# A change to a kernel

A Trainium2 kernel in Tile. Each change is traced through the code before it is run; then its result is given, and at the end why.

## The inputs

From the reference program:

~~~python
D_MODEL = 2048
BATCH = 1
SEQ = 256
DEPTH = 2
GRID_W = 64
CTX_LEN = 256
HEAD_DIM = 128
A_HEADS = D_MODEL // (2 * HEAD_DIM)
A_HALF = HEAD_DIM // 2
B_HEADS = D_MODEL // (2 * HEAD_DIM)
B_KV_HEADS = 2
B_GROUP = B_HEADS // B_KV_HEADS
WINDOW = 128
BLOCK = 128
ROPE_BASE = 10000.0
D_MIX = (A_HEADS + B_HEADS) * HEAD_DIM
Q_COLS = (A_HEADS + B_HEADS) * HEAD_DIM
KV_COLS = 2 * A_HEADS * HEAD_DIM + 2 * B_KV_HEADS * HEAD_DIM
KV_SPLITS = [A_HEADS * HEAD_DIM, 2 * A_HEADS * HEAD_DIM, 2 * A_HEADS * HEAD_DIM + B_KV_HEADS * HEAD_DIM]
IN_ATTN = Q_COLS + KV_COLS
HY_ORDER = 2
HY_EMB = 33
HY_FILTER_W = 64
HY_SHORT = 3
HY_DECAY_TARGET = 1e-2
HY_MAX_DECAY_PCT = 0.3
HY_MIN_DECAY_PCT = 1.5
D_FF = 5632
FFN_CONV = 3
EPS = 1e-6
NEG = -1e30
kernel_name = 'hybrid_diffattn_swa_hyena_dit'
~~~

The reference program's inputs, by name, type and shape:

~~~text
x: float32 [1, 256, 2048]
c: float32 [1, 2048]
ctx: float32 [1, 256, 2048]
c_ctx: float32 [2048]
ada_w: float32 [2, 2048, 12288]
ada_b: float32 [2, 12288]
norm1_g: float32 [2, 2048]
norm2_g: float32 [2, 2048]
attn_w_in: float32 [1, 2048, 4608]
attn_w_out: float32 [1, 2048, 2048]
a_q_g: float32 [1, 64]
a_k_g: float32 [1, 64]
a_lam_q1: float32 [1, 64]
a_lam_k1: float32 [1, 64]
a_lam_q2: float32 [1, 64]
a_lam_k2: float32 [1, 64]
a_sub_g: float32 [1, 128]
b_q_g: float32 [1, 128]
b_k_g: float32 [1, 128]
b_sink: float32 [1, 8]
hy_w_in: float32 [1, 2048, 6144]
hy_b_in: float32 [1, 6144]
hy_sconv_w: float32 [1, 3, 6144]
hy_sconv_b: float32 [1, 6144]
hy_f_w0: float32 [1, 33, 64]
hy_f_b0: float32 [1, 64]
hy_f_w1: float32 [1, 64, 64]
hy_f_b1: float32 [1, 64]
hy_f_w2: float32 [1, 64, 64]
hy_f_b2: float32 [1, 64]
hy_f_freq: float32 [1, 64]
hy_f_w3: float32 [1, 64, 8192]
hy_d: float32 [1, 2, 2048]
hy_w_out: float32 [1, 2048, 2048]
ffn_w_gate: float32 [2, 2048, 5632]
ffn_w_val: float32 [2, 2048, 5632]
ffn_conv_w: float32 [2, 3, 5632]
ffn_conv_b: float32 [2, 5632]
ffn_w_down: float32 [2, 5632, 2048]
~~~

## The kernel

This version passes the check below. Parts that the changes do not touch are left out, as marked.

~~~python
import math
from collections import deque
from contextlib import ExitStack, nullcontext
import numpy as np
import concourse.bass as bass
import concourse.tile as tile
from concourse import mybir
from concourse.masks import make_identity
from concourse._compat import with_exitstack
F32 = mybir.dt.float32
F32R = mybir.dt.float32r
I32 = mybir.dt.int32
AF = mybir.ActivationFunctionType
ALU = mybir.AluOpType
AX = mybir.AxisListType
P = 128
D = 2048
T = 256
KT = D // P
NF = 5632
NFT = NF // P
NCH = NF // 512
GRID_W = 64
EPS = 1e-6
NEG = -1e30
QC = 2048
HEMB = 33
HW = 64
COLS = {}
def _col_layout():
    off = 0
    for name, n in (
        ("s", 2 * KT), ("ada_b", 2 * 96), ("n1", 2 * KT), ("n2", 2 * KT), ("hb", 48), ("hsw", 3 * 48),
        ("hsb", 48), ("hd", 2 * KT), ("cw", 2 * 3 * NFT), ("cb", 2 * NFT), ("subg", 1),
        ("fb", 3), ("freq", 1),
    ):
        COLS[name] = (off, n)
        off += n
    return off
NCOLS = _col_layout()
ROWS = {}
def _row_layout():
    off = 0
    for name, n in (("ga", 2 * 64), ("gb", 2 * 128), ("lam", 4 * 64), ("sink", 8)):
        ROWS[name] = (off, n)
        off += n
    return off
NROWS = _row_layout()
ADA_LATER = [(0, 2), (0, 3), (0, 4), (0, 5)] + [(1, j) for j in range(6)]
def _cols(v):
    v = np.asarray(v)
    return v.reshape(v.shape[:-1] + (-1, P)).transpose((v.ndim,) + tuple(range(v.ndim))).reshape(P, -1)
def _twice(v):
    return np.concatenate([v, v], axis=0)
def host_layout(i):
    a = {k: np.asarray(v) for k, v in i.items()}
    def tr(x):
        return np.ascontiguousarray(x[0].T.reshape(KT, P, T).transpose(1, 0, 2))
# ... lines 59 to 67 left out
    def blocks(w):
        w = w.reshape(w.shape[:-2] + (w.shape[-2] // 256, 2, P, w.shape[-1] // 512, 512))
        n = w.ndim - 5
        return w.transpose(tuple(range(n)) + (n, n + 3, n + 2, n + 1, n + 4))
# ... lines 72 to 88 left out
def constants():
    f32 = np.float32
    L = T
    def rope(dim):
        rows = L // GRID_W
        row = np.repeat(np.arange(rows, dtype=f32), GRID_W)
        col = np.tile(np.arange(GRID_W, dtype=f32), rows)
        n_f = dim // 4
        inv = (f32(10000.0) ** (-np.arange(n_f, dtype=f32) / f32(n_f))).astype(f32)
        ang = np.stack([row[:, None] * inv, col[:, None] * inv], axis=1).astype(np.float64)
        c, s = np.cos(ang), np.sin(ang)
        cc = np.stack([c, c], axis=2).reshape(L, dim)
        ss = np.stack([s, -s], axis=2).reshape(L, dim)
        return [v.reshape(2, P, dim).transpose(1, 0, 2).reshape(P, 2 * dim) for v in (cc, ss)]
# ... lines 103 to 132 left out
TAB = {"ca": 0, "sa": 128, "cb": 256, "sb": 512, "mask": 768}
MAGIC = 12582912.0
C1 = 6.28125
_r2 = 2.0 * math.pi - C1
C2 = float(np.float32(np.round(_r2 * 2.0**21) / 2.0**21))
C3 = float(np.float32(2.0 * math.pi - C1 - C2))
PI_F = 3.1415925
START_RATE = 2.0, 1.4
Q_RATE = 5.0
O_RATE = 4.0
KV_ADA, Q_ADA, O_ADA, HY_ADA, HO_ADA = 1.9, 0.7, 0.8, 0.45, 0.6
F0_ADA, F1_ADA = (0.7, 0.6), (0.4, 0.2)
EV_RATE, FLY, LAG = 1.0, 6, 4
DCS = (0, 1), (2,), (3,)
GAP = 3, 5
FILL1, FILL2 = 2.0, 0.8
F_RATE, HY_RATE, HO_RATE = 0.3, 1.2, 2.0
@with_exitstack
def trunk_kernel(ctx, tc, out, xT, cT, cols, rows, f_w0, f_w12, f_w3, ada_w, ada_t, w_in, w_out, hw_in, hw_out,
                 wg, wv, wd, k_tab, k_fg, k_z, k_decay):
    nc = tc.nc
    V, A, PE, SP, G = nc.vector, nc.scalar, nc.tensor, nc.sync, nc.gpsimd
    NQ4, NS2, NRAW, NW, NAR = 24, 7, 6, 3, 6
    pool = ctx.enter_context(tc.tile_pool(name="pool", bufs=1))
    psum = ctx.enter_context(tc.tile_pool(name="psum", bufs=1, space=bass.MemoryType.PSUM))
    dram = ctx.enter_context(tc.tile_pool(name="dram", bufs=1, space=bass.MemoryType.DRAM))
    uid = [0]
    def nm(s):
        uid[0] += 1
        return f"{s}{uid[0]}"
    def q4(shape, dt=F32, name="q"):
        return pool.tile(shape, dt, tag="q4", bufs=NQ4, name=nm(name))
    def s2(shape, dt=F32, name="s"):
        return pool.tile(shape, dt, tag="s2", bufs=NS2, name=nm(name))
    def s1(shape, dt=F32, name="u"):
        return pool.tile(shape, dt, tag="s1", bufs=6, name=nm(name))
    def er(name):
        return pool.tile([P, 512], F32, tag="er", bufs=4, name=nm(name))
    def tiny(shape, name="t"):
        return pool.tile(shape, F32, tag="tiny", bufs=40, name=nm(name))
    def small(n):
        return pool.tile([P, n], F32, tag="small", bufs=4, name=nm("m")) if n > 8 else tiny([P, n])
    lab = ["x"]
    class Ring:
        def __init__(self, *banks):
            self.banks = banks
            self.i = 0
        def __call__(self):
            b = self.banks[self.i % len(self.banks)]
            self.i += 1
            return psum.tile([P, 512], F32, tag=f"bank{b}", bufs=1, name=nm(f"ps{b}_{lab[0]}_"))
        def four(self):
            return [self() for _ in range(4)]
    LO4, HI4 = Ring(0, 1, 2, 3), Ring(4, 5, 6, 7)
    def keep(shape, name, dt=F32):
        return pool.tile(shape, dt, tag=name, name=nm(name))
# ... lines 189 to 191 left out
    ident = keep([P, P], "ident")
    ones = keep([P, P], "ones")
    adaV = keep([P, 2, 6, KT], "adaV")
    cada = keep([P, 2, KT], "cada")
    invn = keep([P, 2, KT], "invn")
    SP.dma_start(cst, cols)
    def col(name, i=0, n=1):
        o, _ = COLS[name]
        return cst[:, o + i: o + i + n]
    def row(name, i=0, n=None):
        o, m = ROWS[name]
        return rw[:, o + i: o + i + (m if n is None else n)]
    V.memset(ones, 1.0)
    make_identity(nc, ident)
    class Bg:
        def __init__(self):
            self.q = deque()
            self.credit = 0.0
        def add(self, gen, name=None):
            self.q.append((gen, name))
        def step(self, rate):
            self.credit += rate
            while self.credit >= 1.0 and self.q:
                self.credit -= 1.0
                self.one()
            if not self.q:
                self.credit = 0.0
        def one(self):
            keep_ = lab[0]
            lab[0] = self.q[0][1] or "bg"
            try:
                next(self.q[0][0])
            except StopIteration:
                self.q.popleft()
            lab[0] = keep_
        def drain(self, name=None):
            while self.q and (name is None or any(n == name for _, n in self.q)):
                self.one()
    bg, ev_bg = Bg(), Bg()
    def need(*what):
        for lj in what:
            ada_bg.drain(lj)
    calm = [False]
    fill_bg, fill_rate = Bg(), [0.0]
    def drive(gen, rate, ada_rate=0.0):
        up = isinstance(ada_rate, tuple)
        for now in gen:
            if now == "down":
                up = False
                continue
            ada_bg.step(0.0 if calm[0] else ada_rate if not isinstance(ada_rate, tuple) else ada_rate[0] if up else ada_rate[1])
            ev_bg.step(EV_RATE)
            fill_bg.step(fill_rate[0])
            bg.step(rate)
    def wload(src, tag="raw"):
        raw = pool.tile([P, 2, 512], F32, tag=tag, bufs={"raw": NRAW, "araw": NAR}.get(tag, NW), name=nm(f"raw_{lab[0]}_"))
        SP.dma_start(raw, src)
        return raw
    def wsplit(raw):
        hi = pool.tile([P, 2, 512], F32R, tag="whi", bufs=NW, name=nm(f"whi_{lab[0]}_"))
        lo = pool.tile([P, 2, 512], F32R, tag="wlo", bufs=NW, name=nm(f"wlo_{lab[0]}_"))
        A.copy(hi, raw)
        V.tensor_tensor(lo, raw, hi, op=ALU.subtract)
        return hi, lo
    def products(terms):
        terms = list(terms)
        for p in range(3):
            for o, lh, ll, rh, rl, first, last in terms:
                PE.matmul(o, ll if p == 2 else lh, rl if p == 1 else rh, start=first and p == 0, stop=last and p == 2,
                          skip_group_check=True)
    def mm3(o, lh, ll, rh, rl, first, last, **kw):
        PE.matmul(o, lh, rh, start=first, stop=False, **kw)
        PE.matmul(o, lh, rl, start=False, stop=False, **kw)
        PE.matmul(o, ll, rh, start=False, stop=last, **kw)
    def turn(bank):
        for i in range(4):
            with tc.issue_after(last(PE)):
                PE.transpose(bank[:, i * P:(i + 1) * P], ident, ident)
    def split(hi, lo, src):
        A.copy(hi, src)
        V.tensor_tensor(lo, src, hi, op=ALU.subtract)
    def newton(y, v, n):
        t = small(n)
        V.tensor_scalar(t.bitcast(I32), v.bitcast(I32), 1, None, op0=ALU.logical_shift_right)
        V.tensor_scalar(y.bitcast(I32), t.bitcast(I32), -1, 0x5F1FFFF9, op0=ALU.mult, op1=ALU.add)
        V.tensor_tensor(t, y, y, op=ALU.mult)
        V.scalar_tensor_tensor(out=t, in0=t, scalar=-0.703952253, in1=v, op0=ALU.mult, op1=ALU.mult)
        V.scalar_tensor_tensor(out=y, in0=t, scalar=0.703952253 * 2.38924456, in1=y, op0=ALU.add, op1=ALU.mult)
        V.tensor_tensor(t, y, y, op=ALU.mult)
        V.tensor_tensor(t, t, v, op=ALU.mult)
        V.scalar_tensor_tensor(out=t, in0=t, scalar=-10.0 / 3.0, in1=t, op0=ALU.add, op1=ALU.mult)
        V.tensor_scalar(t, t, 0.375, 1.875, op0=ALU.mult, op1=ALU.add)
        V.tensor_tensor(y, y, t, op=ALU.mult)
    def rstd_of(accs, ps):
        pss = ps()
        n = len(accs)
        for tt in range(2):
            for i, a in enumerate(accs):
                PE.matmul(pss[:, tt: tt + 1], a[:, tt * P:(tt + 1) * P], ones[:, 0:1], start=i == 0, stop=i == n - 1)
        v = tiny([P, 2])
        V.tensor_scalar(v, pss[:, 0:2], 1.0 / D, EPS, op0=ALU.mult, op1=ALU.add)
        y = tiny([P, 2])
        newton(y, v, 2)
        pb = ps()
        dg = s2([P, T])
        for tt in range(2):
            V.tensor_scalar(dg[:, tt * P:(tt + 1) * P], ident, y[:, tt: tt + 1], None, op0=ALU.mult)
            PE.matmul(pb[:, tt * P:(tt + 1) * P], ones, dg[:, tt * P:(tt + 1) * P], start=True, stop=True)
        return pb[:, 0:T]
    def square_into(acc, x, first):
        if first:
            A.activation(acc, x, AF.Square)
        else:
            sq = s2([P, T])
            A.activation(sq, x, AF.Square)
            V.tensor_tensor(acc, acc, sq, op=ALU.add)
    class Normed:
        def __init__(self, xg, pb, gain, sh):
            self.a = (xg, pb, gain, sh)
            self.done = {}
        def get(self, g):
            if g not in self.done:
                xg, pb, gain, sh = self.a
                hi = q4([P, 4, T], F32R, "hhi")
                lo = q4([P, 4, T], F32R, "hlo")
                t = q4([P, 4, T], F32, "ht") if pb is not None else xg[g]
                for k in range(4):
                    kt = 4 * g + k
                    if pb is not None:
                        V.tensor_tensor(t[:, k], xg[g][:, k], pb, op=ALU.mult)
                    if g:
                        A.activation(t[:, k], t[:, k], AF.Identity, bias=sh[:, kt:kt + 1], scale=gain[:, kt:kt + 1])
                        A.copy(hi[:, k], t[:, k])
                    else:
                        A.activation(hi[:, k], t[:, k], AF.Identity, bias=sh[:, kt:kt + 1], scale=gain[:, kt:kt + 1])
                        V.tensor_scalar(t[:, k], t[:, k], gain[:, kt:kt + 1], sh[:, kt:kt + 1], op0=ALU.mult, op1=ALU.add)
                    V.tensor_tensor(lo[:, k], t[:, k], hi[:, k], op=ALU.subtract)
                self.done[g] = (hi, lo)
            return self.done[g]
        def all(self):
            return [self.get(g) for g in range(4)]
    sl = pool.tile([P, KT, 32], F32, tag="qs", bufs=2, name="sl")
# ... lines 334 to 336 left out
    A.activation(sg, cs2, AF.Exp, scale=-1.0)
    V.tensor_scalar(sg, sg, 1.0, None, op0=ALU.add)
# ... lines 339 to 341 left out
    V.tensor_copy(slat, sl[:, :, 0])
    def last(eng):
        return next(i for i in reversed(nc.cur_bb.bb.instructions) if i.engine == eng.engine)
    slB = keep([P, D], "slB")
    def spread_s(ps):
        for i in range(4):
            dg = s2([P, 512], F32, "dg")
            for k in range(4):
                A.activation(dg[:, k * P:(k + 1) * P], ident, AF.Copy, scale=slat[:, 4 * i + k:4 * i + k + 1])
            pb = ps()
            PE.matmul(pb, ones, dg, start=True, stop=True)
            A.copy(slB[:, i * 512:(i + 1) * 512], pb)
    class Ada:
        def __init__(self):
            self.todo, self.fly = deque(), deque()
            self.sums, self.done = {}, set()
            self.credit = 0.0
        def add(self, *what):
            for lj in what:
                self.todo.extend((lj, kt, h) for kt in range(KT) for h in range(2))
        def one(self):
            if self.todo:
                lj, kt, h = self.todo.popleft()
                raw = pool.tile([P, 1024], F32, tag="araw", bufs=NAR, name=nm("araw_ada_"))
                SP.dma_start(raw, ada_t[ADA_LATER.index(lj), kt, h])
                self.fly.append((raw, lj, kt, h))
                if len(self.fly) <= LAG:
                    return
            if self.fly:
                raw, lj, kt, h = self.fly.popleft()
                if lj not in self.sums:
                    self.sums[lj] = pool.tile([P, 2, KT], F32, tag="asum", bufs=2, name=nm("asum"))
                acc = self.sums[lj]
                with tc.issue_after(last(V)):
                    V.scalar_tensor_tensor(out=raw, in0=raw, scalar=1.0, in1=slB[:, h * 1024:(h + 1) * 1024],
                                           op0=ALU.mult, op1=ALU.mult, accum_out=acc[:, h, kt:kt + 1])
                if (kt, h) == (KT - 1, 1):
                    l, j = lj
                    V.tensor_tensor(acc[:, 0], acc[:, 0], acc[:, 1], op=ALU.add)
                    V.tensor_tensor(adaV[:, l, j], acc[:, 0], col("ada_b", l * 96 + j * KT, KT), op=ALU.add)
                    self.done.add(lj)
        def step(self, rate):
            self.credit += rate
            while self.credit >= 1.0 and (self.todo or self.fly):
                self.credit -= 1.0
                self.one()
            if not self.todo and not self.fly:
                self.credit = 0.0
        def drain(self, lj):
            while lj not in self.done:
                self.one()
    ada_bg = Ada()
    def gain_of(g, sc, name):
        a = pool.tile([P, KT], F32, tag="gain", bufs=2, name=nm(name))
        V.scalar_tensor_tensor(out=a, in0=sc, scalar=1.0, in1=g, op0=ALU.add, op1=ALU.mult)
        return a
    spec = [[dram.tile([P, 4, 512], F32, name=f"spec{o}{dc}") for dc in range(4)] for o in range(2)]
    def split_const(off, n, name, out=None):
        hi, lo = out or (q4([P, n], F32R, name + x) for x in "hl")
        for h in range(n // 512):
            t = s2([P, 512], F32, "fgt")
            c = slice(512 * h, 512 * h + 512)
            SP.dma_start(t, k_fg[:, off + 512 * h: off + 512 * h + 512])
            split(hi[:, c], lo[:, c], t)
        return hi, lo
    ftag = [LO4]
    layers = []
    def filter_net():
        zt = s2([HEMB, T])
        SP.dma_start(zt, k_z)
        w0 = s1([HEMB, HW])
        SP.dma_start(w0, f_w0)
        w12 = s2([HW, 4 * HW])
        SP.dma_start(w12[:, 0:2 * HW], f_w12)
        A.copy(w12[:, 2 * HW:3 * HW], w12[:, HW:2 * HW])
        yield
        a = zt
        for i in range(3):
            m = P if i == 2 else HW
            p = ftag[0]()
            PE.matmul(p[:m, :T], w0 if i == 0 else w12[:, 0:HW] if i == 1 else w12[:, HW:3 * HW], a, start=True, stop=True)
            u = s2([m, T])
            V.tensor_scalar(u, p[:m, :T], col("fb", i)[:m], col("freq")[:m], op0=ALU.add, op1=ALU.mult)
            k = s2([m, T])
            V.tensor_scalar(k, u, 1.0 / (2.0 * math.pi), MAGIC, op0=ALU.mult, op1=ALU.add)
            V.tensor_scalar(k, k, MAGIC, None, op0=ALU.subtract)
            for c in (C1, C2, C3):
                V.scalar_tensor_tensor(out=u, in0=k, scalar=-c, in1=u, op0=ALU.mult, op1=ALU.add)
            V.tensor_scalar(u, u, PI_F, -PI_F, op0=ALU.min, op1=ALU.max)
            a = s2([m, T])
            A.activation(a, u, AF.Sin)
            yield
        V.memset(a[HW:, 0:1], 0.0)
        for src in range(2):
            if src:
                V.tensor_scalar(a[HW:], a[HW:], -1.0, None, op0=ALU.mult)
            hi, lo = (keep([P, T], f"fa{n}{src}", F32R) for n in "hl")
            split(hi, lo, a)
            layers.append((hi, lo))
    def filters(dcs, spare=False):
        if not dcs:
            return
        fhl = q4([P, 1024], F32R, "fm")
        split_const(0, 512, "f", (fhl[:, 0:512], fhl[:, 512:1024]))
        fh, fl = (fhl[:, i * 512:(i + 1) * 512].rearrange("p (t f) -> p t f", t=2) for i in range(2))
        w3v = f_w3.rearrange("w (o d c) -> w o d c", o=2, d=2)
        late = []
        def finish():
            for dst, sums in late:
                V.reciprocal(dst, sums)
            late.clear()
        def samples(o, dc, w3, dec, hl):
            nn = []
            for tt in range(2):
                ab = []
                for i, (sh, sl_) in enumerate(layers):
                    p = ftag[0]()
                    t = slice(tt * P, (tt + 1) * P)
                    mm3(p, sh[:, t], sl_[:, t], w3[0][:, o], w3[1][:, o], True, True)
                    h = s2([P, 512], F32, "hf")
                    V.tensor_tensor(h, p, dec[:, tt], op=ALU.mult)
                    split(hl[2 * i][:, tt], hl[2 * i + 1][:, tt], h)
                    A.activation(h, h, AF.Abs)
                    ab.append(h)
                    finish()
                    yield
                V.tensor_tensor(ab[0], ab[0], ab[1], op=ALU.max)
                nn.append(ab[0])
            V.tensor_tensor(nn[0], nn[0], nn[1], op=ALU.add)
            pn = ftag[0]()
            for c in range(4):
                PE.matmul(pn[:, c:c + 1], nn[0][:, c * P:(c + 1) * P], ones[:, 0:1], start=True, stop=True)
            late.append((invn[:, o, dc * 4:dc * 4 + 4], pn[:, 0:4]))
        def spectra(o, dc, hl):
            for half in range(2):
                so = q4([P, 2, 512], F32, "spo")
                xh, xl = hl[2 * half], hl[2 * half + 1]
                c = slice(half * P, (half + 1) * P)
                pe, po = ftag[0](), ftag[0]()
                mm3(pe, fh[:, 0, c], fl[:, 0, c], xh[:, 0], xl[:, 0], True, True)
                mm3(po, fh[:, 1, c], fl[:, 1, c], xh[:, 1], xl[:, 1], True, True)
                e = s2([P, 512], F32, "se")
                A.activation(e, pe, AF.Copy, scale=1.0 / (2 * T))
                V.scalar_tensor_tensor(out=so[:, 0], in0=po, scalar=1.0 / (2 * T), in1=e, op0=ALU.mult, op1=ALU.add)
                V.scalar_tensor_tensor(out=so[:, 1], in0=po, scalar=(half * 2 - 1) / (2 * T), in1=e, op0=ALU.mult,
                                       op1=ALU.subtract if half else ALU.add)
                yield
                A.dma_start(spec[o][dc][:, 2 * half:2 * half + 2], so)
        before = []
        for dc in dcs:
            if spare:
                w3 = pool.tile([P, 2, 512], F32, tag="araw", bufs=NAR, name=nm("w3"))
                dec = pool.tile([P, 2, 512], F32, tag="araw", bufs=NAR, name=nm("dec"))
            else:
                w3, dec = (q4([P, 2, 512], F32, "w3") for _ in range(2))
            for d in range(2):
                SP.dma_start(w3[d * HW:(d + 1) * HW], w3v[:, :, d, dc * 512:(dc + 1) * 512])
            SP.dma_start(dec, k_decay[:, :, dc * 512:(dc + 1) * 512])
            w3s = [q4([P, 2, 512], F32R, "w3s") for _ in range(2)]
            split(*w3s, w3)
            yield
            for o in range(2):
                hl = [q4([P, 2, 512], F32R, "fhl") for _ in range(4)]
                yield from samples(o, dc, w3s, dec, hl)
                if spare and before:
                    yield from spectra(*before.pop())
                before.append((o, dc, hl))
        if not spare:
            fill_rate[0] = 0.0
        finish()
        for b in before:
            yield from spectra(*b)
    def load_x(src, name):
        g = []
        for i in range(4):
            t = q4([P, 4, T], F32, name)
            SP.dma_start(t, src[:, 4 * i:4 * i + 4])
            g.append(t)
        return g
    def stream_norm(src, res):
        xg = load_x(src, "x0")
        res.extend(xg)
        yield
        acc = None
        for g in range(4):
            sq = q4([P, 4, T], F32, "sq0")
            A.activation(sq, xg[g], AF.Square)
            if acc is None:
                acc = sq
            else:
                V.tensor_tensor(acc, acc, sq, op=ALU.add)
            yield
        pb = rstd_of([acc[:, k] for k in range(4)], ST)
        for g in range(4):
            for k in range(4):
                V.tensor_tensor(xg[g][:, k], xg[g][:, k], pb, op=ALU.mult)
            yield
    tabA = q4([P, 1024], F32, "tabA")
    tabB = q4([P, 1024], F32, "tabB")
    LAM_INIT = 0.8 - 0.6 * math.exp(0.0)
    mask = keep([P, 2, P], "mask")
    nlam = keep([P, 1], "lam")
    subg = keep([P, 1], "subg")
    def tA(i, tt):
        return tabA[:, (i * 2 + tt) * 64:(i * 2 + tt) * 64 + 64]
    def tB(i, tt):
        return tabB[:, (i * 2 + tt) * P:(i * 2 + tt) * P + P]
    def attn_tables():
        SP.dma_start(rw, rows[:, 0:NROWS - 8].broadcast_to([P, NROWS - 8]))
        SP.dma_start(sink, rows[:, NROWS - 8:NROWS].broadcast_to([P, 8]))
        raw = q4([P, 1024], F32, "tabs")
        SP.dma_start(raw, k_tab[:, 0:1024])
        ga, gb = row("ga"), row("gb")
        for i in range(4):
            for tt in range(2):
                o = (TAB["sa"] if i % 2 else TAB["ca"]) + tt * 64
                V.scalar_tensor_tensor(out=tA(i, tt), in0=raw[:, o:o + 64], scalar=0.125 if i < 2 else 1.0,
                                       in1=ga[:, i // 2 * 64:(i // 2 + 1) * 64], op0=ALU.mult, op1=ALU.mult)
                o = (TAB["sb"] if i % 2 else TAB["cb"]) + tt * P
                V.scalar_tensor_tensor(out=tB(i, tt), in0=raw[:, o:o + P], scalar=P ** -0.5 if i < 2 else 1.0,
                                       in1=gb[:, i // 2 * P:(i // 2 + 1) * P], op0=ALU.mult, op1=ALU.mult)
# ... lines 563 to 568 left out
        V.tensor_reduce(e, pr, axis=AX.X, op=ALU.add)
# ... lines 570 to 598 left out
        V.tensor_tensor(o3, x3, cg_.unsqueeze(1).broadcast_to([P, nh, n]), op=ALU.mult)
# ... lines 600 to 604 left out
    def in_proj(c0, banks, with_ctx):
        for hf in range(8):
            wh, wl = wsplit(wload(w_in[hf, c0 // 512]))
            terms = []
            for k2 in range(2):
                kt = hf * 2 + k2
                for b in range(len(banks)):
                    sh, sl_ = (hN if b < 2 else cN).get(kt // 4)
                    t = slice((b % 2) * P, (b % 2 + 1) * P)
                    terms.append((banks[b], sh[:, kt % 4, t], sl_[:, kt % 4, t], wh[:, k2], wl[:, k2], kt == 0, kt == KT - 1))
            products(terms)
            yield
# ... lines 617 to 620 left out
    def transposes(ps, o, n):
        p = ps()
        for i in range(n):
            PE.transpose(p[:, i * P:(i + 1) * P], o[:, i * P:(i + 1) * P], ident)
        return p[:, 0:n * P].rearrange("p (n t) -> p n t", t=P)
# ... lines 626 to 648 left out
    oT, left, seen, raw8, ss8 = {}, {}, {}, {}, {}
    US, UT = Ring(2, 3, 4, 5), Ring(6, 7)
    units = deque()
    def attn_unit(h, qt, qT, grp):
# ... lines 653 to 705 left out
        on = raw8[grp][:, n]
# ... lines 707 to 712 left out
        on, ss = raw8[grp], ss8[grp]
# ... lines 714 to 721 left out
        for hp in range(2):
# ... lines 723 to 727 left out
            yield
        left[grp] = 0
    def attn_pipe():
        fly = deque()
        while True:
            if units and len(fly) < FLY:
                fly.append(attn_unit(*units.popleft()))
            if not fly:
                if not sum(left.values()) and len(left) == 4:
                    return
                yield
            for g in list(fly):
                if next(g, StopIteration) is StopIteration:
                    fly.remove(g)
                else:
                    yield
# ... lines 744 to 747 left out
    AD, ST = Ring(4, 5), Ring(0, 1)
    ftag[0] = Ring(6, 7, 2, 3)
    g0, gc0 = (pool.tile([P, KT], F32, tag="gain", bufs=2, name=nm("g")) for _ in range(2))
    def ada_block(g):
        gs = slice(4 * g, 4 * g + 4)
        tags = ("raw", "whi", "raw", "wlo"), ("raw", "araw", "raw", "araw")
        for j in (1, 0):
            lab[0] = f"ada{j}{g}"
            pv = AD()
            for i in range(0, 8, 2):
                raws = [wload(ada_w[i + n, 4 * j + g], tags[g > 0][(i + n) % 4]) for n in range(2)]
                for q in range(4):
                    PE.matmul(pv[32 * q:32 * q + 32], sl[:, 2 * i + q], raws[q // 2][:, q % 2],
                              start=i == 0, stop=i == 6, tile_position=(0, 32 * q))
                yield
            st = s2([P, 512], F32, "adast")
            A.copy(st, pv)
            pt = AD()
            for b in range(4):
                PE.matmul(pt[:, 2 * b:2 * b + 2], st[:, b * P:(b + 1) * P], sel, start=True, stop=True)
            for s, dst in enumerate((adaV[:, 0, j, gs], cada[:, j, gs])):
                V.tensor_tensor(dst, pt[:, 0:8].rearrange("p (b s) -> p b s", s=2)[:, :, s], col("ada_b", j * KT + 4 * g, 4), op=ALU.add)
            if j == 1:
                for a, sc in ((g0, adaV[:, 0, 1, gs]), (gc0, cada[:, 1, gs])):
                    V.scalar_tensor_tensor(out=a[:, gs], in0=sc, scalar=1.0, in1=col("n1", 4 * g, 4), op0=ALU.add, op1=ALU.mult)
    bg.add(filter_net(), "filters")
    bg.add(filters(DCS[0], True), "filters")
    norm_bg = Bg()
    xg, cg = [], []
    norm_bg.add(stream_norm(xT, xg), "nx")
    norm_bg.add(stream_norm(cT, cg), "nc")
    hN = Normed(xg, None, g0, adaV[:, 0, 0])
    cN = Normed(cg, None, gc0, cada[:, 0])
    KV0 = QC
    kvs = (("kv", KV0 + 2048, 0), ("k", KV0, 0), ("k", KV0 + 512, 1), ("v", KV0 + 1024, 0), ("v", KV0 + 1536, 1))
    for _ in range(3):
        bg.one()
    norm_bg.one()
    for _ in range(3):
        bg.one()
    first = None
    for g in range(4):
        for i, _ in enumerate(ada_block(g)):
            bg.step(START_RATE[g > 0])
            norm_bg.step(2.5)
            if g and i in (4, 7):
                lab[0] = "kv0"
                next(first)
        if not g:
            norm_bg.drain()
            ftag[0] = Ring(6, 7)
            banks = LO4.four()
            first = in_proj(kvs[0][1], banks, True)
        hN.get(g)
        cN.get(g)
    lab[0] = "kv0"
    for _ in range(3):
        bg.step(1.0)
    for _ in first:
        bg.step(4.0)
    bg.drain()
    spread_s(HI4)
    ada_bg.add(*ADA_LATER)
    attn_tables()
    bg.add(evac_kv(kvs[0][0], banks, LO4, kvs[0][2]), "evkv0")
    for c, (kind, c0, grp) in enumerate(kvs):
        if c == 0:
            continue
        lab[0] = f"kv{c}"
        ring = LO4 if c % 2 == 0 else HI4
        banks = ring.four()
        drive(in_proj(c0, banks, True), 1.0, KV_ADA)
        bg.drain()
        bg.add(evac_kv(kind, banks, ring, grp), f"evkv{c}")
    def evac_q(kind, srcs, grp):
        og = grp + (0 if kind == "a" else 2)
        n = 64 if kind == "a" else P
        rs = yield from group_rstd(srcs, 512 // n, n)
        tab = tA if kind == "a" else tB
        for b in range(2):
            o = rope(srcs[b], rs[b], 512 // n, n, None, tab(0, b), tab(1, b))
            yield
            if b == 0:
                qT = q4([P, 4, T], F32, "qT")
            A.copy(qT[:, :, b * P:(b + 1) * P], transposes(UT, o, 4))
            yield
        left[og] = 8
        for i in range(4):
            for qt in range(2):
                units.append((og * 4 + i, qt, qT, og))
    QM = Ring(0, 1)
    for c, (kind, c0, grp) in enumerate((("a", 0, 0), ("a", 512, 1), ("b", 1024, 0), ("b", 1536, 1))):
        lab[0] = f"q{c}"
        banks = [QM() for _ in range(2)]
        drive(in_proj(c0, banks, False), Q_RATE, Q_ADA)
        srcs = []
        for b in banks:
            t = pool.tile([P, 512], F32, tag="qs", bufs=2, name=nm("qs"))
            A.copy(t, b)
            srcs.append(t)
        ev_bg.add(evac_q(kind, srcs, grp), f"evq{c}")
        if c == 0:
            bg.add(attn_pipe(), "attn")
    def proj_out(w, passes, xsplit, gate, xs, accs, hook=lambda half, left: None):
        acc = pool.tile([P, T], F32, tag="sqacc", bufs=2, name=nm("sqacc"))
        accs.append(acc)
        def evac(final, half, banks, ct):
            g = half * 8 + ct
            xt = xs[g // 4][:, g % 4]
            V.scalar_tensor_tensor(out=xt, in0=banks[ct // 2][:, (ct % 2) * T:(ct % 2 + 1) * T], scalar=gate[:, g:g + 1], in1=xt, op0=ALU.mult, op1=ALU.add)
            if final and g < 12:
                square_into(acc, xt, g == 0)
            elif final:
                accs.append(s2([P, T], F32, "sq"))
                A.activation(accs[-1], xt, AF.Square)
        def term(banks, ct, wh, wl, k2, xh, xl, k, first, last):
            c = ct % 4
            return (banks[ct // 2][:, (ct % 2) * T:(ct % 2 + 1) * T], wh[:, k2, c * P:(c + 1) * P], wl[:, k2, c * P:(c + 1) * P],
                    xh[:, k], xl[:, k], first, last)
        for p, (order, rings) in enumerate(passes):
            final = p == len(passes) - 1
            n = len(order)
            for half in range(2):
                lab[0] = f"proj{p}{half}"
                banks = rings[half].four()
                if n > 3:
                    turn(banks[0])
                for i, kg in enumerate(order):
                    calm[0] = final and half == 1 and i == n - 1
                    if final:
                        hook(half, n - 1 - i)
                    xh, xl = xsplit(kg)
                    src = lambda sub, j: w[kg * 2 + sub, half * 2 + j]
                    if i < n - 1:
                        for sub in range(2):
                            for j in range(2):
                                wh, wl = wsplit(wload(src(sub, j)))
                                products(term(banks, j * 4 + c, wh, wl, k2, xh, xl, sub * 2 + k2,
                                              i == 0 and sub * 2 + k2 == 0 and c % 2 == 0, False)
                                         for k2 in range(2) for c in range(4))
                                yield
                    else:
                        for j in range(2):
                            ws = [wsplit(wload(src(sub, j))) for sub in range(2)]
                            for c in range(4):
                                ct = j * 4 + c
                                products([term(banks, ct, *ws[k // 2], k % 2, xh, xl, k, n == 1 and k == 0 and ct % 2 == 0, k == 3)
                                          for k in range(4)])
                                if c % 2:
                                    with tc.high_priority() if final else nullcontext():
                                        evac(final, half, banks, ct - 1)
                                        evac(final, half, banks, ct)
                                    yield
    def ffn(l, hN, xs, accs, hook=lambda half, left: None):
        prod = [None] * NCH
        def evac(ch, banks):
            for c in range(4):
                ft = ch * 4 + c
                g, v = banks[c][:, 0:T], banks[c][:, T:2 * T]
                cw = lambda k: col("cw", (l * 3 + k) * NFT + ft)
                t = s2([P, T], F32, "fg")
                A.activation(t, g, AF.Identity, bias=col("cb", l * NFT + ft), scale=cw(1))
                V.scalar_tensor_tensor(out=t[:, 1:], in0=g[:, :T - 1], scalar=cw(0), in1=t[:, 1:], op0=ALU.mult, op1=ALU.add)
                V.scalar_tensor_tensor(out=t[:, :T - 1], in0=g[:, 1:], scalar=cw(2), in1=t[:, :T - 1], op0=ALU.mult, op1=ALU.add)
                A.activation(t, t, AF.Gelu_apprx_tanh)
                V.tensor_tensor(prod[ch][:, c], t, v, op=ALU.mult)
                yield
        for ch in range(NCH):
            lab[0] = f"ffn{l}.{ch}"
            ring = HI4 if ch % 2 == 0 else LO4
            banks = ring.four()
            if ch in (1, 2, 5):
                turn(banks[0])
            for hf in range(8):
                calm[0] = ch == 0 and hf < 2
                hh, hl = hN.get(hf // 2)
                for i, w in enumerate((wg, wv)):
                    wh, wl = wsplit(wload(w[l, hf, ch]))
                    products((banks[c][:, i * T:(i + 1) * T], wh[:, kt % 2, c * P:(c + 1) * P], wl[:, kt % 2, c * P:(c + 1) * P],
                              hh[:, kt % 4], hl[:, kt % 4], kt == 0 and i == 0, kt == KT - 1)
                             for kt in (hf * 2, hf * 2 + 1) for c in range(4))
                    yield
            bg.drain()
            prod[ch] = q4([P, 4, T], F32, "prod")
            bg.add(evac(ch, banks), f"evf{ch}")
        def xsplit(kg):
            if kg == NCH - 1:
                bg.drain()
            hi = q4([P, 4, T], F32R, "ph")
            lo = q4([P, 4, T], F32R, "pl")
            split(hi, lo, prod[kg])
            return hi, lo
        need((l, 5))
        yield "down"
        yield from proj_out(wd[l], [(list(range(NCH)), (LO4, HI4))], xsplit, adaV[:, l, 5], xs, accs, hook)
    OUT_PASSES = [([0, 1, 2], (LO4, LO4)), ([3], (LO4, HI4))]
    xs = load_x(xT, "xs")
    accs = []
    lab[0] = "out"
    US.banks, US.i = (4, 5), 0
    osp = {}
    def o_split(kg):
        while kg not in left:
            ev_bg.one()
        while left[kg]:
            bg.one()
        if kg not in osp:
            hi = q4([P, 4, T], F32R, "oh")
            lo = q4([P, 4, T], F32R, "ol")
            split(hi, lo, oT[kg])
            osp[kg] = (hi, lo)
        return osp[kg]
    def fill(dcs, at, rate):
        def hook(*now):
            ftag[0] = HI4 if now[0] == 0 else LO4
            if dcs and now == at:
                fill_bg.add(filters(dcs), "fill")
                fill_bg.one()
                fill_rate[0] = rate
        return hook
    def fill_steps(n):
        for _ in range(n):
            if fill_bg.q:
                with tc.issue_after(wait_for[0]):
                    fill_bg.one()
    wait_for = [None]
    def main_done():
        wait_for[0] = last(PE)
        fill_rate[0] = 0.0
    need((0, 2))
    drive(proj_out(w_out, OUT_PASSES, o_split, adaV[:, 0, 2], xs, accs, fill(DCS[1], (0, 0), FILL1)), O_RATE, O_ADA)
    need((0, 2), (0, 3), (0, 4))
    g2 = gain_of(col("n2", 0, KT), adaV[:, 0, 4], "g2")
    main_done()
    fill_steps(GAP[0])
    with tc.high_priority():
        hN = Normed(xs, rstd_of(accs, LO4), g2, adaV[:, 0, 3])
    fill_steps(GAP[1])
    with tc.high_priority():
        hN.get(0)
    fill_steps(40)
    accs = []
    drive(ffn(0, hN, xs, accs, fill(DCS[2], (1, 4), FILL2)), F_RATE, F0_ADA)
    need((1, 0), (1, 1))
    g1 = gain_of(col("n1", KT, KT), adaV[:, 1, 1], "g1")
    main_done()
    fill_steps(GAP[0])
    with tc.high_priority():
        hN = Normed(xs, rstd_of(accs, LO4), g1, adaV[:, 1, 0])
    fill_steps(GAP[1])
    with tc.high_priority():
        hN.get(0)
    fill_steps(40)
    xsp = dram.tile([P, KT, T], F32, name="xsp")
    for g in range(4):
        SP.dma_start(xsp[:, 4 * g:4 * g + 4], xs[g])
    dih, dil = split_const(512, 1024, "di")
    dh, dl, ih, il = dih[:, 0:512], dil[:, 0:512], dih[:, 512:1024], dil[:, 512:1024]
    zb = keep([P, 48], "zb")
    V.tensor_tensor(zb, col("hb", 0, 48), col("hsw", 48, 48), op=ALU.mult)
    V.tensor_tensor(zb, zb, col("hsb", 0, 48), op=ALU.add)
    zs = {}
    def hy_proj(dc, part):
        lab[0] = f"hy{dc}{part}"
        banks = [LO4() for _ in range(2)]
        c0 = part * D + dc * 512
        for hf in range(8):
            wh, wl = wsplit(wload(hw_in[hf, c0 // 512]))
            hh, hl = hN.get(hf // 2)
            products((banks[c // 2][:, (c % 2) * T:(c % 2 + 1) * T], wh[:, kt % 2, c * P:(c + 1) * P], wl[:, kt % 2, c * P:(c + 1) * P],
                      hh[:, kt % 4], hl[:, kt % 4], kt == 0 and c % 2 == 0, kt == KT - 1)
                     for kt in (hf * 2, hf * 2 + 1) for c in range(4))
            yield
        z = q4([P, 4, T], F32, f"z{part}")
        zs[dc, part] = z
        for c in range(4):
            ct = part * KT + dc * 4 + c
            u = s2([P, T], F32, "hu")
            b = banks[c // 2][:, (c % 2) * T:(c % 2 + 1) * T]
            sw = lambda k: col("hsw", k * 48 + ct)
            A.activation(u, b, AF.Identity, bias=col("hb", ct))
            A.activation(z[:, c], b, AF.Identity, bias=zb[:, ct:ct + 1], scale=sw(1))
            V.scalar_tensor_tensor(out=z[:, c, 1:], in0=u[:, :T - 1], scalar=sw(0), in1=z[:, c, 1:], op0=ALU.mult, op1=ALU.add)
            V.scalar_tensor_tensor(out=z[:, c, :T - 1], in0=u[:, 1:], scalar=sw(2), in1=z[:, c, :T - 1], op0=ALU.mult, op1=ALU.add)
    def hy_conv(dc, o, u, gate):
        sp = [q4([P, 2, 512], F32, "sp") for _ in range(2)]
        for i in range(2):
            SP.dma_start(sp[i], spec[o][dc][:, 2 * i:2 * i + 2])
        vh = q4([P, 2, 512], F32R, "vh")
        vl = q4([P, 2, 512], F32R, "vl")
        for i, op in enumerate((ALU.add, ALU.subtract)):
            e = s2([P, 4, P], F32, "fold")
            V.tensor_tensor(e, u[:, :, 0:P], u[:, :, T - 1:P - 1:-1], op=op)
            p = HI4()
            for c in range(4):
                PE.transpose(p[:, c * P:(c + 1) * P], e[:, c], ident)
            split(vh[:, i], vl[:, i], p)
            yield
        ys = []
# ... lines 1047 to 1097 left out
    h2s = {}
    def convs(dc):
        yield from hy_conv(dc, 0, zs[dc, 0], zs[dc, 1])
        yield from hy_conv(dc, 1, zs[dc, 1], zs[dc, 2])
        z = zs.pop((dc, 2))
        hi, lo = q4([P, 4, T], F32R, "h2h"), q4([P, 4, T], F32R, "h2l")
        for k in range(0, 4, 2):
            split(hi[:, k:k + 2], lo[:, k:k + 2], z[:, k:k + 2])
        h2s[dc] = hi, lo
    for dc in range(4):
# ... lines 1108 to 1111 left out
    def h2split(kg):
        while kg not in h2s:
            bg.one()
        return h2s[kg]
    xs = []
# ... lines 1117 to 1120 left out
    accs = []
# ... lines 1122 to 1126 left out
        hN = Normed(xs, rstd_of(accs, LO4), g2, adaV[:, 1, 3])
# ... lines 1128 to 1131 left out
_INS = ["xT", "cT", "cols", "rows", "f_w0", "f_w12", "f_w3", "ada_w", "ada_t", "w_in", "w_out", "hw_in", "hw_out",
        "wg", "wv", "wd", "k_tab", "k_fg", "k_z", "k_decay"]
def kernel(**inputs):
    import concourse.bacc as _bacc
    from concourse.bass_utils import run_bass_kernel_spmd as _run
    arrays = host_layout(inputs)
    nc = _bacc.Bacc("TRN2", target_bir_lowering=False, num_devices=1, dynamic_dma_scratch_size=1024)
    aps = {n: nc.dram_tensor(n, arrays[n].shape, mybir.dt.from_np(arrays[n].dtype), kind="ExternalInput").ap() for n in _INS}
    o = nc.dram_tensor("out", (P, KT, T), F32, kind="ExternalOutput").ap()
    with tile.TileContext(nc) as tc:
        trunk_kernel(tc, o, **aps)
    r = _run(nc, [{n: arrays[n] for n in _INS}], core_ids=[0])
    y = np.asarray(r.results[0]["out"])
    return np.ascontiguousarray(y.transpose(1, 0, 2).reshape(D, T).T).reshape(1, T, D)
~~~

## The check

Each version is built for the chip and then run in the instruction-level simulator with its race detector on. The run must end, and the outputs must be finite and agree with the reference within bounds. A version can fail by a data race, a semaphore race, a deadlock, NaN or inf, wrong values, a read of memory that it has not written, or a refusal by the build. The simulator fills memory that was never written with NaN and refuses most reads of bytes that still belong to an earlier tile. Tile gives a tile its slot at its first write; tiles of one tag take their slots in the order in which the code first writes them, while other ready work may be reordered; a deadlock over slots is found when the kernel is built.

## Change 1, to the kernel above

~~~diff
--- before.py
+++ after.py
@@ -143,16 +143,13 @@
 KV_ADA, Q_ADA, O_ADA, HY_ADA, HO_ADA = 1.9, 0.7, 0.8, 0.45, 0.6
 F0_ADA, F1_ADA = (0.7, 0.6), (0.4, 0.2)
 EV_RATE, FLY, LAG = 1.0, 6, 4
-DCS = (0, 1), (2,), (3,)
-GAP = 3, 5
-FILL1, FILL2 = 2.0, 0.8
 F_RATE, HY_RATE, HO_RATE = 0.3, 1.2, 2.0
 @with_exitstack
 def trunk_kernel(ctx, tc, out, xT, cT, cols, rows, f_w0, f_w12, f_w3, ada_w, ada_t, w_in, w_out, hw_in, hw_out,
                  wg, wv, wd, k_tab, k_fg, k_z, k_decay):
     nc = tc.nc
     V, A, PE, SP, G = nc.vector, nc.scalar, nc.tensor, nc.sync, nc.gpsimd
-    NQ4, NS2, NRAW, NW, NAR = 24, 7, 6, 3, 6
+    NQ4, NS2, NRAW, NW, NAR = 24, 11, 6, 3, 6
     pool = ctx.enter_context(tc.tile_pool(name="pool", bufs=1))
     psum = ctx.enter_context(tc.tile_pool(name="psum", bufs=1, space=bass.MemoryType.PSUM))
     dram = ctx.enter_context(tc.tile_pool(name="dram", bufs=1, space=bass.MemoryType.DRAM))
@@ -167,7 +164,7 @@
     def s1(shape, dt=F32, name="u"):
         return pool.tile(shape, dt, tag="s1", bufs=6, name=nm(name))
     def er(name):
-        return pool.tile([P, 512], F32, tag="er", bufs=4, name=nm(name))
+        return s2([P, 512], F32, name)
     def tiny(shape, name="t"):
         return pool.tile(shape, F32, tag="tiny", bufs=40, name=nm(name))
     def small(n):
@@ -232,7 +229,6 @@
         for lj in what:
             ada_bg.drain(lj)
     calm = [False]
-    fill_bg, fill_rate = Bg(), [0.0]
     def drive(gen, rate, ada_rate=0.0):
         up = isinstance(ada_rate, tuple)
         for now in gen:
@@ -241,7 +237,6 @@
                 continue
             ada_bg.step(0.0 if calm[0] else ada_rate if not isinstance(ada_rate, tuple) else ada_rate[0] if up else ada_rate[1])
             ev_bg.step(EV_RATE)
-            fill_bg.step(fill_rate[0])
             bg.step(rate)
     def wload(src, tag="raw"):
         raw = pool.tile([P, 2, 512], F32, tag=tag, bufs={"raw": NRAW, "araw": NAR}.get(tag, NW), name=nm(f"raw_{lab[0]}_"))
@@ -438,9 +433,7 @@
             hi, lo = (keep([P, T], f"fa{n}{src}", F32R) for n in "hl")
             split(hi, lo, a)
             layers.append((hi, lo))
-    def filters(dcs, spare=False):
-        if not dcs:
-            return
+    def filters(dcs):
         fhl = q4([P, 1024], F32R, "fm")
         split_const(0, 512, "f", (fhl[:, 0:512], fhl[:, 512:1024]))
         fh, fl = (fhl[:, i * 512:(i + 1) * 512].rearrange("p (t f) -> p t f", t=2) for i in range(2))
@@ -450,67 +443,65 @@
             for dst, sums in late:
                 V.reciprocal(dst, sums)
             late.clear()
-        def samples(o, dc, w3, dec, hl):
-            nn = []
+        mags = []
+        def samples(o, dc, i, w3, dec, hl):
+            sh, sl_ = layers[i]
             for tt in range(2):
-                ab = []
-                for i, (sh, sl_) in enumerate(layers):
-                    p = ftag[0]()
-                    t = slice(tt * P, (tt + 1) * P)
-                    mm3(p, sh[:, t], sl_[:, t], w3[0][:, o], w3[1][:, o], True, True)
-                    h = s2([P, 512], F32, "hf")
-                    V.tensor_tensor(h, p, dec[:, tt], op=ALU.mult)
-                    split(hl[2 * i][:, tt], hl[2 * i + 1][:, tt], h)
-                    A.activation(h, h, AF.Abs)
-                    ab.append(h)
-                    finish()
-                    yield
-                V.tensor_tensor(ab[0], ab[0], ab[1], op=ALU.max)
-                nn.append(ab[0])
-            V.tensor_tensor(nn[0], nn[0], nn[1], op=ALU.add)
+                p = ftag[0]()
+                t = slice(tt * P, (tt + 1) * P)
+                mm3(p, sh[:, t], sl_[:, t], w3[:, 0], w3[:, 1], True, True)
+                h = s2([P, 512], F32, "hf")
+                V.tensor_tensor(h, p, dec[:, tt], op=ALU.mult)
+                split(hl[0][:, tt], hl[1][:, tt], h)
+                A.activation(h, h, AF.Abs)
+                if i:
+                    V.tensor_tensor(mags[tt], mags[tt], h, op=ALU.max)
+                else:
+                    mags.append(h)
+                finish()
+                yield
+            if not i:
+                return
+            V.tensor_tensor(mags[0], mags[0], mags[1], op=ALU.add)
             pn = ftag[0]()
             for c in range(4):
-                PE.matmul(pn[:, c:c + 1], nn[0][:, c * P:(c + 1) * P], ones[:, 0:1], start=True, stop=True)
+                PE.matmul(pn[:, c:c + 1], mags[0][:, c * P:(c + 1) * P], ones[:, 0:1], start=True, stop=True)
+            mags.clear()
             late.append((invn[:, o, dc * 4:dc * 4 + 4], pn[:, 0:4]))
-        def spectra(o, dc, hl):
-            for half in range(2):
-                so = q4([P, 2, 512], F32, "spo")
-                xh, xl = hl[2 * half], hl[2 * half + 1]
-                c = slice(half * P, (half + 1) * P)
-                pe, po = ftag[0](), ftag[0]()
-                mm3(pe, fh[:, 0, c], fl[:, 0, c], xh[:, 0], xl[:, 0], True, True)
-                mm3(po, fh[:, 1, c], fl[:, 1, c], xh[:, 1], xl[:, 1], True, True)
-                e = s2([P, 512], F32, "se")
-                A.activation(e, pe, AF.Copy, scale=1.0 / (2 * T))
-                V.scalar_tensor_tensor(out=so[:, 0], in0=po, scalar=1.0 / (2 * T), in1=e, op0=ALU.mult, op1=ALU.add)
-                V.scalar_tensor_tensor(out=so[:, 1], in0=po, scalar=(half * 2 - 1) / (2 * T), in1=e, op0=ALU.mult,
-                                       op1=ALU.subtract if half else ALU.add)
-                yield
-                A.dma_start(spec[o][dc][:, 2 * half:2 * half + 2], so)
-        before = []
+        def spectra(o, dc, half, hl):
+            xh, xl = hl
+            c = slice(half * P, (half + 1) * P)
+            pe, po = ftag[0](), ftag[0]()
+            mm3(pe, fh[:, 0, c], fl[:, 0, c], xh[:, 0], xl[:, 0], True, True)
+            mm3(po, fh[:, 1, c], fl[:, 1, c], xh[:, 1], xl[:, 1], True, True)
+            e = s2([P, 512], F32, "se")
+            A.activation(e, pe, AF.Copy, scale=1.0 / (2 * T))
+            for f in range(2):
+                so = s2([P, 512], F32, "spo")
+                V.scalar_tensor_tensor(out=so, in0=po, scalar=(half * 2 - 1 if f else 1) / (2 * T), in1=e, op0=ALU.mult,
+                                       op1=ALU.subtract if f and half else ALU.add)
+                A.dma_start(spec[o][dc][:, 2 * half + f], so)
+            yield
+        before = None
         for dc in dcs:
-            if spare:
-                w3 = pool.tile([P, 2, 512], F32, tag="araw", bufs=NAR, name=nm("w3"))
-                dec = pool.tile([P, 2, 512], F32, tag="araw", bufs=NAR, name=nm("dec"))
-            else:
-                w3, dec = (q4([P, 2, 512], F32, "w3") for _ in range(2))
-            for d in range(2):
-                SP.dma_start(w3[d * HW:(d + 1) * HW], w3v[:, :, d, dc * 512:(dc + 1) * 512])
+            dec = q4([P, 2, 512], F32, "dec")
             SP.dma_start(dec, k_decay[:, :, dc * 512:(dc + 1) * 512])
-            w3s = [q4([P, 2, 512], F32R, "w3s") for _ in range(2)]
-            split(*w3s, w3)
-            yield
             for o in range(2):
-                hl = [q4([P, 2, 512], F32R, "fhl") for _ in range(4)]
-                yield from samples(o, dc, w3s, dec, hl)
-                if spare and before:
-                    yield from spectra(*before.pop())
-                before.append((o, dc, hl))
-        if not spare:
-            fill_rate[0] = 0.0
+                raw = s2([P, 512], F32, "w3")
+                for d in range(2):
+                    SP.dma_start(raw[d * HW:(d + 1) * HW], w3v[:, o, d, dc * 512:(dc + 1) * 512])
+                w3 = q4([P, 2, 512], F32R, "w3")
+                split(w3[:, 0], w3[:, 1], raw)
+                if not o:
+                    yield
+                for i in range(2):
+                    hl = [q4([P, 2, 512], F32R, "fhl") for _ in range(2)]
+                    yield from samples(o, dc, i, w3, dec, hl)
+                    if before:
+                        yield from spectra(*before)
+                    before = o, dc, i, hl
         finish()
-        for b in before:
-            yield from spectra(*b)
+        yield from spectra(*before)
     def load_x(src, name):
         g = []
         for i in range(4):
@@ -771,7 +762,7 @@
                 for a, sc in ((g0, adaV[:, 0, 1, gs]), (gc0, cada[:, 1, gs])):
                     V.scalar_tensor_tensor(out=a[:, gs], in0=sc, scalar=1.0, in1=col("n1", 4 * g, 4), op0=ALU.add, op1=ALU.mult)
     bg.add(filter_net(), "filters")
-    bg.add(filters(DCS[0], True), "filters")
+    bg.add(filters(range(4)), "filters")
     norm_bg = Bg()
     xg, cg = [], []
     norm_bg.add(stream_norm(xT, xg), "nx")
@@ -848,7 +839,7 @@
         ev_bg.add(evac_q(kind, srcs, grp), f"evq{c}")
         if c == 0:
             bg.add(attn_pipe(), "attn")
-    def proj_out(w, passes, xsplit, gate, xs, accs, hook=lambda half, left: None):
+    def proj_out(w, passes, xsplit, gate, xs, accs):
         acc = pool.tile([P, T], F32, tag="sqacc", bufs=2, name=nm("sqacc"))
         accs.append(acc)
         def evac(final, half, banks, ct):
@@ -874,8 +865,6 @@
                     turn(banks[0])
                 for i, kg in enumerate(order):
                     calm[0] = final and half == 1 and i == n - 1
-                    if final:
-                        hook(half, n - 1 - i)
                     xh, xl = xsplit(kg)
                     src = lambda sub, j: w[kg * 2 + sub, half * 2 + j]
                     if i < n - 1:
@@ -898,7 +887,7 @@
                                         evac(final, half, banks, ct - 1)
                                         evac(final, half, banks, ct)
                                     yield
-    def ffn(l, hN, xs, accs, hook=lambda half, left: None):
+    def ffn(l, hN, xs, accs):
         prod = [None] * NCH
         def evac(ch, banks):
             for c in range(4):
@@ -939,7 +928,7 @@
             return hi, lo
         need((l, 5))
         yield "down"
-        yield from proj_out(wd[l], [(list(range(NCH)), (LO4, HI4))], xsplit, adaV[:, l, 5], xs, accs, hook)
+        yield from proj_out(wd[l], [(list(range(NCH)), (LO4, HI4))], xsplit, adaV[:, l, 5], xs, accs)
     OUT_PASSES = [([0, 1, 2], (LO4, LO4)), ([3], (LO4, HI4))]
     xs = load_x(xT, "xs")
     accs = []
@@ -957,47 +946,22 @@
             split(hi, lo, oT[kg])
             osp[kg] = (hi, lo)
         return osp[kg]
-    def fill(dcs, at, rate):
-        def hook(*now):
-            ftag[0] = HI4 if now[0] == 0 else LO4
-            if dcs and now == at:
-                fill_bg.add(filters(dcs), "fill")
-                fill_bg.one()
-                fill_rate[0] = rate
-        return hook
-    def fill_steps(n):
-        for _ in range(n):
-            if fill_bg.q:
-                with tc.issue_after(wait_for[0]):
-                    fill_bg.one()
-    wait_for = [None]
-    def main_done():
-        wait_for[0] = last(PE)
-        fill_rate[0] = 0.0
     need((0, 2))
-    drive(proj_out(w_out, OUT_PASSES, o_split, adaV[:, 0, 2], xs, accs, fill(DCS[1], (0, 0), FILL1)), O_RATE, O_ADA)
+    drive(proj_out(w_out, OUT_PASSES, o_split, adaV[:, 0, 2], xs, accs), O_RATE, O_ADA)
     need((0, 2), (0, 3), (0, 4))
     g2 = gain_of(col("n2", 0, KT), adaV[:, 0, 4], "g2")
-    main_done()
-    fill_steps(GAP[0])
     with tc.high_priority():
         hN = Normed(xs, rstd_of(accs, LO4), g2, adaV[:, 0, 3])
-    fill_steps(GAP[1])
     with tc.high_priority():
         hN.get(0)
-    fill_steps(40)
     accs = []
-    drive(ffn(0, hN, xs, accs, fill(DCS[2], (1, 4), FILL2)), F_RATE, F0_ADA)
+    drive(ffn(0, hN, xs, accs), F_RATE, F0_ADA)
     need((1, 0), (1, 1))
     g1 = gain_of(col("n1", KT, KT), adaV[:, 1, 1], "g1")
-    main_done()
-    fill_steps(GAP[0])
     with tc.high_priority():
         hN = Normed(xs, rstd_of(accs, LO4), g1, adaV[:, 1, 0])
-    fill_steps(GAP[1])
     with tc.high_priority():
         hN.get(0)
-    fill_steps(40)
     xsp = dram.tile([P, KT, T], F32, name="xsp")
     for g in range(4):
         SP.dma_start(xsp[:, 4 * g:4 * g + 4], xs[g])
~~~

### Trace

1. The hunks, in the diff's order.
 - Constants `DCS`, `GAP`, `FILL1`, `FILL2` go; `NS2` goes from 7 to 11.
 - `er` allocates from tag `s2` instead of its own tag of 4 buffers.
 - `fill_bg`, `fill_rate` and their line in `drive` go.
 - `filters` works one layer (`i`) at a time. It touches `mags`, `hl` pairs, `w3` per order, `dec` in `q4`, `so` in `s2`, `spec` and `invn`. It leaves tag `araw`.
 - `bg.add(filters(range(4)))` runs all four channel chunks at the start.
 - `hook`, `fill`, `fill_steps`, `main_done` and their calls go.

2. Space. An `er` slot is 512 × 4 = 2048 bytes per partition, and the largest printed `s2` tile is [P, 512] or [P, 4, P] in F32, also 2048. 7·2048 + 4·2048 = 22528 = 11·2048. The total does not grow. `q4` tiles `dec`, `w3` and `hl` are [P, 2, 512] = 4096 bytes, the size of [P, 4, T] and `fm`, so that slot does not grow either.

3. Does the weight load still deliver the right slice? `raw[d * HW:(d + 1) * HW]` takes `w3v[:, o, d, dc * 512:...]`, which is [64, 512]. Both values of d run, so 128 partitions are written before `split(w3[:, 0], w3[:, 1], raw)`. Slot 0 is the rounded part and slot 1 is the remainder. `mm3(..., w3[:, 0], w3[:, 1], ...)` takes rh and rl in that order. The former `w3[0][:, o]` and `w3[1][:, o]` held the same numbers. The outputs of `A.copy` and `tensor_tensor` are F32R and feed F32R matmuls with `layers`, also F32R.

4. `layers[i]` is read when `samples` runs. `filter_net` is ahead of `filters` in the same deque, and `Bg.one` only ever advances `q[0]`. `layers` therefore has both entries before the first pull of `filters`.

5. `mags`, by hand for dc=0, o=0. At i=0, tt=0 and tt=1 append h, so `mags` has two entries and `if not i: return` leaves it. At i=1, `mags[tt]` takes the max with the new h. Then `mags[0] += mags[1]`, four matmuls read it, and `clear()` empties the list. At o=1, i=0 appends afresh. The order on each h is product, split reads, then Abs in place, so the split sees signed values. The result is the former max per tt, then the sum over tt.

6. Spectra signs. With half=0: f=0 has scale +1/(2T) and add; f=1 has −1/(2T) and add, giving e − po. With half=1: f=0 has + and add; f=1 has +1/(2T) and subtract, giving po − e. Before, `so[:, 1]` used `(half * 2 - 1)` with subtract only for half 1: the same. The target `spec[o][dc][:, 2 * half + f]` covers columns 0 to 3 once each, and f=0 is the former `so[:, 0]`. Each instruction has one PSUM tensor input (`po`), with `e` in SBUF, which is legal for VectorE. The DMA source is SBUF.

7. Is every (o, dc, half) emitted? `before` lags by one: at dc=0, o=0, i=0 it is None; at each later i the preceding tuple is emitted. After the last (1, 3, 1), `yield from spectra(*before)` emits it. That is 16 calls for 16 halves. The tuple `o, dc, i, hl` matches `spectra(o, dc, half, hl)`. `finish()` runs before the last spectra, so all eight `invn` parts are written, and `bg.drain()` ends this before the attention phase.

8. PSUM: can a pending `pn` lock the ring? After g=0 the ring is (6, 7). Take `pn` in bank 6; the spectra that follow then want `pe` in 7 and `po` in 6, while the reciprocal of `pn` is written later, in the next `finish()`. The reciprocal needs only the four `pn` matmuls and writes `invn`. It allocates no slot and has no edge to `po`. It is ready work that may go ahead, after which bank 6 is released. The case of `pn` in bank 2 or 3 when `in_proj` takes `LO4` closes in the same way. Release waits for all accessors, so `po` cannot overwrite `pn` unread, nor collide in its bank.

9. `q4`, 24 slots. Within `filters`: fm 1, dec 1, w3 1, the `before` pair 2, the new pair 2 = 7 at most. At the start xg 4 + cg 4 + two squares = 10, making 17. At `cN.get(2)`: hN 6, cN 4 + 2, xg 1, cg 2 = 15, making 22. At `cN.get(3)`: hN 8, cN 6 + 2, cg 1 = 17, making 24 in the worst case. That fits exactly.

10. The pull count sharpens this. `ada_block` yields 8 times. Pulls: 6 by hand, 16 at rate 2.0, 33 at rate 1.4 = 55. `filter_net` uses 5, leaving 50 for `filters`, whose yields are 12 + 13·3 + 1 = 52. Pull 50 ends the second sample of the last i, when the last accessors of `dec` and `w3` are already written. So the filters hold 5 there, and the peak is 22. `tabA`, `tabB` and the raw tables are first written after `bg.drain()`.

11. `s2`, 11 slots, in the start phase. The filters hold two `mags`, and briefly raw or h, or e with two `so`: five or six. `st` of `ada_block` or `dg` of `rstd_of` adds one or two. Under 11. In `filter_net`, zt or a, w12, u, k and the next a make five.

12. `s2` with the merged `er`. The users of `er` are in left-out code, so their hold times are not visible. If code order kept at most 4 `er` and 7 `s2` live, the sum is at most 11 and no cycle can form. The filters no longer overlap attention or the output projection, which takes `hf`, `se` and `fgt` tiles out of that phase. In `proj_out` the four `sq` tiles live until `rstd_of`, which adds `dg`: five. A hold longer than the former tag sizes, resolved only by reordering, cannot be excluded.

13. Removed blocks. `fill_steps` carried only `issue_after(wait_for[0])` on filter work that no longer exists, so no data dependency leaves. The `ftag[0]` changes served only filters. The defaults of `hook` had served callers without one. `last` stays for `turn` and `Ada`. `araw` now serves `ada_block` and `Ada` alone, which is less pressure.

14. DMA ordering. `so` is stored on the ACT queue, and its `s2` slot is reused only after the release, which depends on the DMA. The Trainium skill's DMA page says a DMA's data has landed only at its full semaphore count, and Tile generates that wait. The `spec` reads in `hy_conv` are tracked on the DRAM tile.

15. Forecast: no wrong index, sign or unwritten read appears. The riskiest new access is the first write of an `er` or `so` tile in the merged `s2` tag, closed by `NS2` = 11 = 7 + 4. Next is the `q4` peak in `filters`, closed by the counts of steps 9 and 10. What doubt remains is a slot deadlock through the left-out `er` users. The version should pass.

Verdict before the run: it passes the check (chance of passing: 87 in 100).

### Result

The version passed the check. It also gave the right result on a Trainium2 chip.

## Why change 1 passed

A near version deadlocked:

~~~text
DeadlockException: Deadlock detected!
Tile fhl305_1196 (needed by I-1290, InstTensorTensor from kernel.py::272) is waiting for a slot of tag 'q4' of pool 'pool' (bufs=24); all of that tag's slots are held by dec301_1191, fhl260_1020, fhl261_1021, fhl262_1022, fhl263_1023, fhl302_1193, fhl303_1194, fhl304_1195, fm53_180, hhi166_610, hhi168_624, hhi238_923, hhi240_937, hhi313_1246, hhi315_1260, hlo167_611, hlo169_625, hlo239_924, hlo241_938, hlo314_1247, hlo316_1261, w3300_1188, x0107_384, x044_155.
[cut]
~~~

From that version to this one (the hunks that bear on the fault; 12 others are left out):

~~~diff
--- before.py
+++ after.py
@@ -451,44 +444,47 @@
                 V.reciprocal(dst, sums)
             late.clear()
-        def samples(o, dc, w3, dec, hl):
-            nn = []
+        mags = []
+        def samples(o, dc, i, w3, dec, hl):
+            sh, sl_ = layers[i]
             for tt in range(2):
-                ab = []
-                for i, (sh, sl_) in enumerate(layers):
-                    p = ftag[0]()
-                    t = slice(tt * P, (tt + 1) * P)
-                    mm3(p, sh[:, t], sl_[:, t], w3[o][:, 0], w3[o][:, 1], True, True)
-                    h = s2([P, 512], F32, "hf")
-                    V.tensor_tensor(h, p, dec[:, tt], op=ALU.mult)
-                    split(hl[2 * i][:, tt], hl[2 * i + 1][:, tt], h)
-                    A.activation(h, h, AF.Abs)
-                    ab.append(h)
-                    finish()
-                    yield
-                V.tensor_tensor(ab[0], ab[0], ab[1], op=ALU.max)
-                nn.append(ab[0])
-            V.tensor_tensor(nn[0], nn[0], nn[1], op=ALU.add)
+                p = ftag[0]()
+                t = slice(tt * P, (tt + 1) * P)
+                mm3(p, sh[:, t], sl_[:, t], w3[:, 0], w3[:, 1], True, True)
+                h = s2([P, 512], F32, "hf")
+                V.tensor_tensor(h, p, dec[:, tt], op=ALU.mult)
+                split(hl[0][:, tt], hl[1][:, tt], h)
+                A.activation(h, h, AF.Abs)
+                if i:
+                    V.tensor_tensor(mags[tt], mags[tt], h, op=ALU.max)
+                else:
+                    mags.append(h)
+                finish()
+                yield
+            if not i:
+                return
+            V.tensor_tensor(mags[0], mags[0], mags[1], op=ALU.add)
             pn = ftag[0]()
             for c in range(4):
-                PE.matmul(pn[:, c:c + 1], nn[0][:, c * P:(c + 1) * P], ones[:, 0:1], start=True, stop=True)
+                PE.matmul(pn[:, c:c + 1], mags[0][:, c * P:(c + 1) * P], ones[:, 0:1], start=True, stop=True)
+            mags.clear()
             late.append((invn[:, o, dc * 4:dc * 4 + 4], pn[:, 0:4]))
-        def spectra(o, dc, hl):
-            for half in range(2):
-                so = q4([P, 2, 512], F32, "spo")
-                xh, xl = hl[2 * half], hl[2 * half + 1]
-                c = slice(half * P, (half + 1) * P)
-                pe, po = ftag[0](), ftag[0]()
-                mm3(pe, fh[:, 0, c], fl[:, 0, c], xh[:, 0], xl[:, 0], True, True)
-                mm3(po, fh[:, 1, c], fl[:, 1, c], xh[:, 1], xl[:, 1], True, True)
-                e = s2([P, 512], F32, "se")
-                A.activation(e, pe, AF.Copy, scale=1.0 / (2 * T))
-                V.scalar_tensor_tensor(out=so[:, 0], in0=po, scalar=1.0 / (2 * T), in1=e, op0=ALU.mult, op1=ALU.add)
-                V.scalar_tensor_tensor(out=so[:, 1], in0=po, scalar=(half * 2 - 1) / (2 * T), in1=e, op0=ALU.mult,
-                                       op1=ALU.subtract if half else ALU.add)
-                yield
-                A.dma_start(spec[o][dc][:, 2 * half:2 * half + 2], so)
-        before = []
+        def spectra(o, dc, half, hl):
+            xh, xl = hl
+            c = slice(half * P, (half + 1) * P)
+            pe, po = ftag[0](), ftag[0]()
+            mm3(pe, fh[:, 0, c], fl[:, 0, c], xh[:, 0], xl[:, 0], True, True)
+            mm3(po, fh[:, 1, c], fl[:, 1, c], xh[:, 1], xl[:, 1], True, True)
+            e = s2([P, 512], F32, "se")
+            A.activation(e, pe, AF.Copy, scale=1.0 / (2 * T))
+            for f in range(2):
+                so = s2([P, 512], F32, "spo")
+                V.scalar_tensor_tensor(out=so, in0=po, scalar=(half * 2 - 1 if f else 1) / (2 * T), in1=e, op0=ALU.mult,
+                                       op1=ALU.subtract if f and half else ALU.add)
+                A.dma_start(spec[o][dc][:, 2 * half + f], so)
+            yield
+        before = None
         for dc in dcs:
-            w3s = []
+            dec = q4([P, 2, 512], F32, "dec")
+            SP.dma_start(dec, k_decay[:, :, dc * 512:(dc + 1) * 512])
             for o in range(2):
                 raw = s2([P, 512], F32, "w3")
@@ -497,19 +493,14 @@
                 w3 = q4([P, 2, 512], F32R, "w3")
                 split(w3[:, 0], w3[:, 1], raw)
-                w3s.append(w3)
-            dec = q4([P, 2, 512], F32, "dec")
-            SP.dma_start(dec, k_decay[:, :, dc * 512:(dc + 1) * 512])
-            yield
-            for o in range(2):
-                hl = [q4([P, 2, 512], F32R, "fhl") for _ in range(4)]
-                yield from samples(o, dc, w3s, dec, hl)
-                if spare and before:
-                    yield from spectra(*before.pop())
-                before.append((o, dc, hl))
-        if not spare:
-            fill_rate[0] = 0.0
+                if not o:
+                    yield
+                for i in range(2):
+                    hl = [q4([P, 2, 512], F32R, "fhl") for _ in range(2)]
+                    yield from samples(o, dc, i, w3, dec, hl)
+                    if before:
+                        yield from spectra(*before)
+                    before = o, dc, i, hl
         finish()
-        for b in before:
-            yield from spectra(*b)
+        yield from spectra(*before)
     def load_x(src, name):
         g = []
~~~

A tight place is tag `q4` in the start phase, where all four chunks of `filters(range(4))` run beside `hN.get(g)` and `cN.get(g)`.

The near version's message lists 24 holders:
- 12 `hhi`/`hlo` tiles and two input tiles, `x0107_384` and `x044_155`;
- `fm53_180`, `dec301_1191` and `w3300_1188`;
- `fhl260` to `fhl263`, the previous set, which the pending `spectra` still has to read;
- `fhl302` to `fhl304`.

`fhl305_1196` is the 25th. It comes from `hl = [... for _ in range(4)]`, while `before` keeps another four.

The new loop writes `hl = [... for _ in range(2)]` per `i` and runs `spectra(*before)` after each `samples`. At most 2 + 2 `fhl` tiles live where there were 8, so the same moment needs 14 + 7 = 21 slots. `so` also leaves `q4` for `s2`.

The rule comes from the message and the stated slot behaviour: a first write waits while every slot's tile still has unfinished accessors.

The kernel before change 1 also kept four plus four. Only `DCS[0] = (0, 1)` ran at the start there, with 26 yields after `filter_net`'s 5 pulls. The 33 pulls made by the end of g=1 exhaust it before `hN.get(1)`.

The trace in hindsight. The forecast was right. Steps 9 and 10 decided it. Recounted: filters hold 1 + 1 + 1 + 2 + 2 = 7; `cN.get(3)` has 8 + 8 + 1 = 17; pulls are 6 + 16 + 33 = 55; yields are 12 + 39 + 1 = 52; pull 50 leaves 5 held, so 17 + 5 = 22 of 24. 

Step 15 put the merged `s2` tag first and `q4` second; the near version's message shows a deadlock on `q4`. Step 12 rested on left-out `er` users and a conditional. The pass settles that doubt for the build: no `s2` slot deadlock. Step 8's reordering of the reciprocal leaned on the scheduler, and the pass bears it out.

To carry over. When background work is extended over a phase that shares its pool tag, add up that tag's live tiles at each foreground step, including tiles kept for a delayed consumer such as `before`. Count the generator's pulls to see which tiles coincide.
